# A change to a kernel

A Trainium2 kernel in raw Bass. Each change is traced through the code before it is run; then its result is given, and at the end why.

## The inputs

From the reference program:

~~~python
D_MODEL = 1024
BATCH = 1
SEQ = 2048
DEPTH = 1
MLA_HEADS = 8
MLA_Q_RANK = 256
MLA_KV_RANK = 128
MLA_NOPE_DIM = 64
MLA_ROPE_DIM = 32
MLA_QK_DIM = MLA_NOPE_DIM + MLA_ROPE_DIM
MLA_V_DIM = 64
MLA_WIDTH = MLA_HEADS * MLA_V_DIM
DSA_HEADS = 8
DSA_KV_HEADS = 2
DSA_HEAD_DIM = 64
DSA_WIDTH = DSA_HEADS * DSA_HEAD_DIM
DSA_ROT_DIM = DSA_HEAD_DIM // 4
IDX_HEADS = 8
IDX_DIM = 32
IDX_ROT_DIM = IDX_DIM // 4
INDEX_TOPK_MAX = 256
ROPE_THETA = 500000.0
Q_BLOCK = 128
NORM_EPS = 1e-6
IN_SPLITS = (
    MLA_Q_RANK, MLA_KV_RANK, MLA_ROPE_DIM, MLA_WIDTH,
    DSA_HEADS * DSA_HEAD_DIM, DSA_KV_HEADS * DSA_HEAD_DIM,
    DSA_KV_HEADS * DSA_HEAD_DIM, DSA_WIDTH,
    IDX_HEADS * IDX_DIM, IDX_DIM, IDX_HEADS,
    D_MODEL, D_MODEL,
)
D_IN = sum(IN_SPLITS)
N_MIXERS = 4
EPS = 1e-6
NEG = -1e30
BIG = 1e30
T5_BUCKETS = 32
T5_MAX_DIST = 128
ATTN_HEADS = 16
HEAD_DIM = D_MODEL // ATTN_HEADS
KV_HEADS = 4
GQA = ATTN_HEADS // KV_HEADS
SWA_WINDOW = 128
RWKV_HEAD = 64
def setup_inputs(seed=0):
    out = dict(first_inputs(seed))
    for name, value in second_inputs(seed + 1).items():
        if name != "x":
            out[name + "_2"] = value
    return out
def setup_inputs(seed=0):
    import zlib
    import numpy as np
    out = dict(_drawn_inputs(seed))
    spreads = {}
    factors = {'norm_gain': 8.0,
     'b_merge': 8.0,
     'mla_q_norm': 8.0,
     'mla_kv_norm': 8.0,
     'mla_q_gain': 8.0,
     'mla_k_gain': 8.0,
     'dsa_q_gain': 8.0,
     'dsa_k_gain': 8.0,
     'norm_g_2': 5.798,
     'a_sinks_2': 64.0}
    for name, (base, spread) in spreads.items():
        noise = np.random.default_rng([zlib.crc32(name.encode()), seed]).standard_normal(out[name].shape)
        drawn = base * np.exp(spread * noise) if base else spread * noise
        out[name] = __import__('jax').numpy.asarray(drawn.astype(out[name].dtype))
    for name, factor in factors.items():
        out[name] = (out[name] * factor).astype(out[name].dtype)
    return out
~~~

## The kernel

This version passes the check below. Parts that the changes do not touch are left out, as marked.

~~~python
import math
from contextlib import ExitStack
import numpy as np
import concourse.bass as bass
from concourse import mybir
from concourse.alu_op_type import AluOpType as ALU
F32 = mybir.dt.float32
F32R = mybir.dt.float32r
BF16 = mybir.dt.bfloat16
I32 = mybir.dt.int32
ACT = mybir.ActivationFunctionType
AX = mybir.AxisListType
P = 128
T = 2048
NT = T // P
D = 1024
KD = D // P
GT = 512
# ... lines 19 to 22 left out
HD = 64
KV = 2
# ... lines 25 to 32 left out
WH, WKV, WG = 16, 4, 4
# ... lines 34 to 37 left out
    def __init__(self, nc):
        self.nc, self.live = nc, []
# ... lines 40 to 44 left out
    def end_stage(self):
        self.nc.clear_and_free_semaphores(self.live)
        self.nc.all_engine_barrier()
        self.live = []
class Space:
    def __init__(self, nc, *ranges):
        self.nc, self.ranges = nc, [list(r) for r in ranges]
    def __call__(self, name, shape, dtype=F32):
        size = -(-math.prod(shape[1:]) * (2 if dtype == BF16 else 4) // 32) * 32
        for r in self.ranges:
            if r[1] - r[0] >= size:
                r[0] += size
                return self.nc.alloc_sbuf_tensor_at(name, shape, dtype, offset=r[0] - size)
        raise ValueError(f"no room for {name}")
# ... lines 59 to 91 left out
def stage_front(nc, sem, ident, a, h_dram, qkT, qbT, kbT, qiT, kiT, va, vb, wi, bias, mla):
# ... lines 93 to 99 left out
    with ExitStack() as c:
        sb = lambda n, s, d=F32: c.enter_context(nc.sbuf_tensor(f"b_{n}", s, d))
# ... lines 102 to 112 left out
        ch = sb("ch", [P, 3, P], F32R)
# ... lines 114 to 119 left out
        junk = sb("junk", [P, D], BF16)
# ... lines 121 to 129 left out
        ss, ms, sd, rs = (sb(n, [P, NT]) for n in ("ss", "ms", "sd", "rs"))
# ... lines 131 to 139 left out
        raw = [qk[:].rearrange("p a n -> p (a n)")[:, x * D:(x + 1) * D] for x in range(3)] + [
            sq[:, x * D:(x + 1) * D] for x in range(2)]
        slots = len(raw)
# ... lines 143 to 148 left out
        w_in = sem("b_w_in", n_raw)
        x_in, h_stored = sem("b_x_in", 2), sem("b_h_stored", 2)
# ... lines 151 to 162 left out
        rows = lambda t: slice(t * P, (t + 1) * P)
# ... lines 164 to 169 left out
        def is_turned(eng, use):
            eng.wait_ge(turned, ring[use] + 1)
# ... lines 172 to 400 left out
        def _(dve):
# ... lines 402 to 411 left out
            def turn(use):
# ... lines 413 to 415 left out
                if kind == "X":
                    dve.wait_ge(x_hi, 2 * t + j + 1)
                    for x in range(4):
                        k = 4 * j + x
                        last = nc.vector.scalar_tensor_tensor(
# ... lines 421 to 427 left out
                else:
                    z = place(t, j)
                    dve.wait_ge(t_hi, z + 1)
                    for r0, x0, x1 in turned_parts(j):
                        last = nc.vector.tensor_tensor(tl[0:r0, z % S, x0:x1], src[0:r0, x0:x1],
# ... lines 433 to 532 left out
        def _(pool):
# ... lines 534 to 592 left out
            def gains(t):
# ... lines 594 to 596 left out
                for n in range(2):
                    x = heads(t)[:, H * n:H * n + H]
                    last = g.tensor_tensor(x, x, qk_gain[:, n].unsqueeze(1).broadcast_to([P, H, QK]), ALU.mult)
# ... lines 600 to 709 left out
class Attention:
# ... lines 711 to 731 left out
    def sync_unit(self, sp, n): ...
# ... lines 733 to 735 left out
def schedule(units, behind, lead, output_late, batched):
    steps, late = [], []
    blocks = 0
    for n in range(len(units) + behind):
        m = n - behind
        s_steps = []
        if n < len(units):
            for s in range(4):
                keys = units[n]["keys"][s]
# ... lines 745 to 774 left out
def stage_attention(nc, sem, tag, ident, layer, space):
    units = layer.units
    R, S = layer.depth, layer.split_ring
    steps = schedule(units, R - 1, layer.lead, layer.output_late,
                     layer.batched)
    n_b = [sum(len(u["blocks"]) for u in units[:n]) for n in range(len(units) + 1)]
    A = layer.score_banks
# ... lines 782 to 784 left out
    with ExitStack() as c:
        sb = lambda n, s, d=F32: space(f"{tag}_{n}", s, d)
        probs = [layer.place_probs(space, r) for r in range(R)]
# ... lines 788 to 796 left out
        lower = sb("lower", [HD, GT])
        ot = sb("ot", [HD, 2, GT])
        p_s = c.enter_context(nc.psum_tensor(f"{tag}_p_s", [P, A, GT], F32))
        p_t = c.enter_context(nc.psum_tensor(f"{tag}_p_t", [P, B, GT], F32))
        p_o = c.enter_context(nc.psum_tensor(f"{tag}_p_o", [P, 2, GT], F32))
        scored, moved, shifted, exped, turned, hi_done, lo_done, multiplied, inverted, inv_turned, spread_done, weighed, out_done = (
            sem(f"{tag}_{n}") for n in ("scored", "moved", "shifted", "exped", "turned", "hi_done",
                                        "lo_done", "multiplied", "inverted", "inv_turned", "spread_done",
                                        "weighed", "out_done"))
        stored, lowered = sem(f"{tag}_stored", 2), sem(f"{tag}_lowered")
# ... lines 807 to 813 stand in the diff
            ahead = layer.ahead
            for n in range(ahead):
                layer.load(sp, n)
            for n in range(len(units)):
                if n + ahead < len(units):
                    layer.load(sp, n + ahead)
                if n >= 1:
                    sp.wait_ge(out_done, n)
                    sp.dma_start(layer.store(n - 1), ot[:, (n - 1) % 2]).then_inc(stored[(n - 1) % 2], 16)
                layer.sync_unit(sp, n)
            n = len(units) - 1
            sp.wait_ge(out_done, n + 1)
            sp.dma_start(layer.store(n), ot[:, n % 2]).then_inc(stored[n % 2], 16)
            for p in range(2):
                sp.wait_ge(stored[p], 16 * len(range(p, len(units), 2)))
            layer.sync_end(sp)
        @block.tensor
        def _(pe):
# ... lines 832 to 864 left out
            for step in steps:
                if step[0] == "S":
                    _, n, s, ch, k0, w, last = step
# ... lines 868 to 897 left out
        def _(dve):
            layer.dve_start(dve)
            i = 0
            for step in steps:
                if step[0] == "S":
                    _, n, s, ch, k0, w, last = step
# ... lines 904 to 1004 left out
class Mla(Attention):
    scale = QK ** -0.5
    tag = "mla"
    def __init__(self, nc, qkT, va, oT, bias_job, at, lo_odd):
        self.nc, self.qkT, self.va, self.oT, self.bias_job, self.at = nc, qkT, va, oT, bias_job, at
        self.of = [(h, NG - 1 - g if h % 2 else g) for h in range(H) for g in range(NG)]
        self.units = [dict(keys=[P * (NG * g + s + 1) for s in range(4)],
                           blocks=[(j, max(0, j - 4 * g)) for j in range(4 * g + 4)])
                      for _, g in self.of]
        pairs = {("hi", 0): at, ("hi", 1): at + 7 * H_HALF // 4, ("lo", 0): at + H_HALF, ("lo", 1): lo_odd}
        self.q, self.k = ([[nc.alloc_sbuf_tensor_at(f"mla_{x}_{half}{p}", [QK, T], F32R,
                                                    offset=pairs[half, p] + H_HALF // 8 * z) for p in range(2)]
                           for half in ("hi", "lo")] for z, x in enumerate("qk"))
        self.v = nc.alloc_sbuf_tensor_at("mla_v", [P, 2, NT, P], F32R, offset=at + H_HALF // 4)
        self.first_in = [nc.alloc_semaphore(name=f"mla_first_in{g}") for g in range(NG)]
    def place_probs(self, space, r):
        return self.nc.alloc_sbuf_tensor_at(f"mla_probs{r}", [P, 4, T], F32,
                                            offset=self.at + (5 * r + 2) * H_HALF // 4 - r * H_HALF // 2)
    def setup(self, nc, sem, space, sems):
        sb = lambda n, s, d=F32: space(f"mla_{n}", s, d)
        self.sems = sems
# ... lines 1026 to 1040 left out
    def sync_unit(self, sp, n):
        if n % NG == 2 and n // NG < self.bias_job.pieces:
            self.bias_job.store(sp, n // NG)
        if n == NG * (H - 3):
            self.index_in.load_first(sp)
        if n == NG * (H - 1):
            sp.wait_ge(self.sems["multiplied"], self.sems["n_b"][n])
            self.index_in.load_h(sp, 0)
# ... lines 1049 to 1053 left out
    def load_unit(self, sp, n):
        h, g = n // NG, n % NG
        p = h % 2
        if h == 0:
            at, blocks = slice(g * GT, (g + 1) * GT), slice(4 * g, 4 * g + 4)
            done = self.first_in[g]
# ... lines 1060 to 1065 left out
        for half in range(2):
# ... lines 1067 to 1094 left out
WIDE = 2 * GT
# ... lines 1096 to 1100 left out
H_HALF = NT * KD * P * 4
# ... lines 1102 to 1108 left out
    keys = lambda t: P * (t + 1)
# ... lines 1110 to 1114 left out
    steps, given = [("W", 0), ("W", 1)], 0
# ... lines 1116 to 1131 left out
        before, after = tiles[n - 1] if n else None, tiles[n - 2] if n >= 2 else None
# ... lines 1133 to 1143 left out
        done = 0
# ... lines 1145 to 1158 left out
class IndexInputs:
    def __init__(self, nc, space, at, qiT, kiT, wi, h_dram, w_in, b_merge):
        self.nc, self.qiT, self.kiT, self.wi, self.h_dram, self.w_in, self.b_merge = (
            nc, qiT, kiT, wi, h_dram, w_in, b_merge)
        self.hT = [nc.alloc_sbuf_tensor_at(f"i_hT_{n}", [P, NT, KD, P], F32R, offset=at + H_HALF * x)
                   for x, n in enumerate(("hi", "lo"))]
        sb = lambda n, s, d=F32: space(f"i_{n}", s, d)
        self.q = sb("q", [P, 2, H, P], F32R)
        self.k = sb("k", [P, T], F32R)
        self.w = sb("w", [P, NT, H])
        self.bias_m = sb("bias_m", [P, 16])
        self.ws = sb("ws", [P, KD, P])
        self.k_in, self.bias_in, self.w_loaded = (nc.alloc_semaphore(name=f"i_{n}")
                                                  for n in ("k_in", "bias_in", "w_loaded"))
        self.q_in, self.h_in = ([nc.alloc_semaphore(name=f"i_{n}{x}") for x in range(count)]
                                for n, count in (("q_in", 2), ("h_in", NG)))
    def load_h(self, sp, g):
        s = slice(4 * g, 4 * g + 4)
        for half in range(2):
            sp.dma_start(self.hT[half][:, s].rearrange("p t k n -> p t (k n)").bitcast(F32), self.h_dram[half, :, s])\
                .then_inc(self.h_in[g], 16)
    def load_w(self, sp, n):
        c0 = gate_chunks()[n][0]
        sp.dma_start(self.ws[:], self.w_in[:, c0:c0 + P].rearrange("(k p) n -> p k n", p=P))\
            .then_inc(self.w_loaded, 16)
# ... lines 1184 to 1189 left out
    def load_first(self, sp):
        self.load_w(sp, 0)
        self.load_q(sp, 0, self.q_in[0])
        sp.dma_start(self.w[:], self.wi.rearrange("(t p) h -> p t h", p=P)).then_inc(self.k_in, 16)
        for r in range(4):
            sp.dma_start(self.k[IDX * r:IDX * (r + 1)].bitcast(F32), self.kiT[r % 2]).then_inc(self.k_in, 16)
        self.load_q(sp, 1, self.q_in[1])
        sp.dma_start(self.bias_m[:], self.b_merge.rearrange("(j p) -> p j", p=P),
                     allow_slow_non_contiguous=True).then_inc(self.bias_in, 16)
def stage_index(nc, sem, ident, given, space, mask, gates, after):
    with ExitStack() as c:
        sb = lambda n, s, d=F32: space(f"i_{n}", s, d)
# ... lines 1202 to 1228 left out
        p_s = c.enter_context(nc.psum_tensor("i_p_s", [P, 2, WIDE], F32))
        p_l = c.enter_context(nc.psum_tensor("i_p_l", [P, GT], F32))
        p_g = c.enter_context(nc.psum_tensor("i_p_g", [P, 3, GT], F32))
        stored, w_hi, w_split, filled, evacuated = (
            sem(f"i_{n}") for n in ("stored", "w_hi", "w_split", "filled", "evacuated"))
# ... lines 1234 to 1241 left out
        tiles = index_tiles()
# ... lines 1243 to 1309 left out
        def _(act):
            act.wait_ge(bias_in, 16)
            n = 0
            for step in steps:
# ... lines 1314 to 1321 left out
                elif step[0] == "H":
                    _, t, i = step
                    x, keys = place[t], P * (t + 1)
# ... lines 1325 to 1349 left out
        def _(pool):
            nc.gpsimd.iota(steps8[:], pattern=[[1, 8]], base=0, channel_multiplier=0,
                           allow_small_or_imprecise_dtypes=True).then_inc(consts, 1)
            def fix(t):
                keys = P * (t + 1)
# ... lines 1355 to 1367 left out
            def mask_future(t):
                keys = P * (t + 1)
# ... lines 1370 to 1399 left out
        def _(dve):
# ... lines 1401 to 1405 left out
            for step in steps:
# ... lines 1407 to 1415 left out
                x, keys = place[t], P * (t + 1)
# ... lines 1417 to 1489 left out
class Dsa(Attention):
    scale = HD ** -0.5
    tag = "dsa"
    def __init__(self, nc, qbT, kbT, vb, mask, oT, early, late):
        self.nc, self.qbT, self.kbT, self.vb, self.mask, self.oT = nc, qbT, kbT, vb, mask, oT
        self.k_hi = early("dsa_k_hi", [P, KV, T], F32R)
        self.q = early("dsa_q", [P, 2, H, P], F32R)
        self.m = early("dsa_mask", [P, 2, T], BF16)
        self.k_lo = late("dsa_k_lo", [P, KV, T], F32R)
        self.v = late("dsa_v", [P, NT, KV, P], F32R)
        self.q_in, self.m_in, self.kv_in = ([nc.alloc_semaphore(name=f"dsa_{n}{x}") for x in range(count)]
                                            for n, count in (("q_in", 2), ("m_in", 2), ("kv_in", 2)))
        self.units = [dict(keys=[P * (t + 1)] * 4, blocks=[(j, 0) for j in range(t + 1)])
                      for t in range(NT) for g in range(KV)]
    def setup(self, nc, sem, space, sems):
        self.sems = sems
# ... lines 1506 to 1512 left out
        for x, at in enumerate(self.pieces):
# ... lines 1514 to 1516 left out
    def load_keys(self, sp, x, dst, half):
        at = self.pieces[x]
        src = self.kbT[half].rearrange("(g d) t -> d g t", d=HD)[:, :, at]
        for rows in (slice(0, HD), slice(HD, P)):
            sp.dma_start(dst[rows, :, at].bitcast(F32), src).then_inc(self.kv_in[x], 16)
    def load(self, sp, n):
# ... lines 1523 to 1525 left out
        sp.wait_ge(self.sems["moved"], self.sems["n_s"][KV * (t - 1)])
        self.load_queries(sp, t)
    def load_queries(self, sp, t):
        at, keys = slice(t * P, (t + 1) * P), P * (t + 1)
        for half in range(2):
# ... lines 1531 to 1533 left out
        sp.dma_start(self.m[:, t % 2, 0:keys], self.mask[at, 0:keys]).then_inc(self.m_in[t % 2], 16)
    def wait_scores(self, pe, n):
        t = n // KV
        pe.wait_ge(self.q_in[t % 2], 32 * (t // 2 + 1))
# ... lines 1538 to 1543 stand in the diff
        t, g = n // KV, n % KV
        q = self.q[:, t % 2, 4 * g + s]
        self.nc.tensor.matmul(out, q, self.k_hi[:, g, k0:k0 + w], start=True, stop=False)
        return self.nc.tensor.matmul(out, q, self.k_lo[:, g, k0:k0 + w], start=False, stop=True)
    def bias(self, n, s, k0, w):
        return self.m[:, n // KV % 2, k0:k0 + w]
    def values(self, n, j):
        return self.v[:, j, n % KV]
    def store(self, n):
        t, g = n // KV, n % KV
        rows = self.oT[g * 4 * HD:(g + 1) * 4 * HD, t * P:(t + 1) * P]
# ... lines 1555 to 1565 left out
class BiasJob:
    pieces = 4
    def __init__(self, nc, ctx, one_hot, table, spread):
        self.nc, self.one_hot, self.table, self.spread = nc, one_hot, table, spread
        self.row = ctx.enter_context(nc.sbuf_tensor("t_row", [WH, 3 * P], F32))
    def start(self, sem, ctx, ps):
        sb = lambda n, s: ctx.enter_context(self.nc.sbuf_tensor(f"t_{n}", s, F32))
# ... lines 1573 to 1591 left out
        self.stored = sem("t_stored")
# ... lines 1593 to 1600 left out
CHUNKS = 3
# ... lines 1602 to 1619 left out
class FinalInputs:
    def __init__(self, nc, at, band, w_z, hT, oT):
        self.w_z, self.hT, self.oT, self.gain = w_z, hT, oT, band.gain
        self.zh, self.zl = (nc.alloc_sbuf_tensor_at(f"f_z{half}", [P, KD, D], F32R, offset=at + 2 * BAND_W * x)
                            for x, half in enumerate("hl"))
        self.hs = nc.alloc_sbuf_tensor_at("f_hs", [P, 2, 2, KD, 2 * P], F32R, offset=at + 4 * BAND_W)
        self.x = nc.alloc_sbuf_tensor_at("f_x", [P, 2, D], F32, offset=at + 6 * BAND_W)
        self.a = nc.alloc_sbuf_tensor_at("f_a", [P, KD, 2 * P], F32, offset=at + 6 * BAND_W + 8192)
        self.z_in = [nc.alloc_semaphore(name=f"f_z_in{k}") for k in range(KD)]
        self.h_in = [nc.alloc_semaphore(name=f"f_h_in{x}") for x in range(2)]
        self.a_in = nc.alloc_semaphore(name="f_a_in")
# ... lines 1631 to 1633 left out
        for half in range(2):
# ... lines 1635 to 1639 left out
def stage_banded(nc, sem, ident, x1, rs, band, spread, hT, oT, at, final):
# ... lines 1641 to 1646 left out
    ring = {use: r for r, use in enumerate(uses)}
    with ExitStack() as c:
        space = Space(nc, (at + 6 * BAND_W + 8192, nc.sbuf_usable_end))
        sb = lambda n, s, d=F32: space(f"win_{n}", s, d)
        wh, wl, xt, gain, sink, x_in, const_in = (band.wh, band.wl, band.xt, band.gain, band.sink, band.x_in,
                                                  band.const_in)
# ... lines 1653 to 1669 stand in the diff
        inv = sb("inv", [P, 3, 4])
        p_p = c.enter_context(nc.psum_tensor("win_p_p", [P, 2, GT], F32))
        p_t = c.enter_context(nc.psum_tensor("win_p_t", [P, 3, GT], F32))
        p_s = c.enter_context(nc.psum_tensor("win_p_s", [P, 2, 2, 2 * P], F32))
        p_o = c.enter_context(nc.psum_tensor("win_p_o", [P, GT], F32))
        w_in_done = sem("win_w_in", KD // 2)
        x_stored, stored = (sem(f"win_{n}", 2) for n in ("x_stored", "stored"))
        z_hi, z_lo = sem("win_z_hi"), sem("win_z_lo")
        released = sem("win_released", 3)
        (bias_in, w_hi, w_split, x_hi, projected, k_dup, v_hi, q_hi, evacuated, turned, k_hi,
         scored, moved, shifted, sink_shifted, exped, p_hi, multiplied, summed, inverted, x_normed, normed, lowered,
         out_done) = (
            sem(f"win_{n}") for n in
            ("bias_in", "w_hi", "w_split", "x_hi", "projected", "k_dup", "v_hi", "q_hi",
             "evacuated", "turned", "k_hi", "scored", "moved", "shifted", "sink_shifted", "exped", "p_hi",
# ... lines 1685 to 1694 stand in the diff
        def is_turned(eng, use):
            eng.wait_ge(turned, ring[use] + 1)
        @block.sync
        def _(sp):
            def load_x(t):
                if t >= 2:
                    is_turned(sp, ("X", t - 2, 1))
                band.load_x(sp, t)
            for n in range(KD // 2):
                sp.dma_start(raw[n], band.w_qkv[late * KD // 2 + n]).then_inc(w_in_done[n], 16)
            z_after = {52: (0, 1), 58: (2,), 59: (3, 4), 60: (5,), 61: (6, 7)}
            for m in range(2 * WKV + UNITS):
# ... lines 1707 to 1710 left out
                if u >= 0:
                    t, g = divmod(u, WKV)
                    sp.wait_ge(out_done, u + 1)
                    sp.dma_start(oT[g * 4 * HD:(g + 1) * 4 * HD, t * P:(t + 1) * P].rearrange("(h d) t -> d h t", d=HD),
                                 ot[0:HD, u % 2].rearrange("p (h t) -> p h t", t=P)).then_inc(stored[u % 2], 16)
# ... lines 1716 to 1782 left out
        def _(pe):
# ... lines 1784 to 1800 left out
            def project(t, ch, part):
# ... lines 1802 to 1808 left out
                for k in (2 * part, 2 * part + 1):
                    if t == 0 and ch == late:
                        pe.wait_ge(w_split, k + 1)
                    last = mm3(nc.tensor, p_p[:, use % 2], (xh[:, t % 2, k], xl[:, t % 2, k]),
                               (wh[ch][:, k], wl[ch][:, k]), start=k == 0, stop=k == KD - 1)
                if part == 3:
                    last.then_inc(projected, 1)
            def score(u):
# ... lines 1817 to 1836 stand in the diff
                pe.wait_ge(normed, u + 1)
                if r >= 3:
                    pe.wait_ge(released[r % 3], r // 3)
                for x in range(4):
                    last = nc.tensor.transpose(p_t[:, r % 3, x * P:(x + 1) * P],
                                               probs[:, u % 3, x, j * P:(j + 1) * P], ident[:])
                last.then_inc(turned, 1)
            def values(u):
                t, g = divmod(u, WKV)
                blocks = [(1, t % 4)] if t == 0 else [(0, (t - 1) % 4), (1, t % 4)]
                pe.wait_ge(evacuated, CHUNKS * t + 1)
                if u >= 1:
                    pe.wait_ge(out_done, u)
# ... lines 1850 to 1872 left out
        def _(act):
            def evacuate(t, ch):
                use = CHUNKS * t + ch
                act.wait_ge(projected, use + 1)
# ... lines 1877 to 1883 stand in the diff
                    last.then_inc(k_dup, 1)
                    if t >= 4:
                        act.wait_ge(multiplied, WKV * (t - 2))
# ... lines 1887 to 1894 stand in the diff
                kind, t, j = use
                r = ring[use]
                src = p_t[:, r % 3].rearrange("p (a t) -> p a t", t=P)
                if kind == "Q" and j % 2:
                    return
                is_turned(act, use)
                if kind == "X":
                    if t >= 2:
                        act.wait_ge(projected, CHUNKS * (t - 1))
                        act.wait_ge(x_stored[t % 2], 32 * (t // 2))
                    nc.scalar.activation(xh[:, t % 2, 4 * j:4 * j + 4], src, ACT.Copy).then_inc(x_hi, 1)
# ... lines 1906 to 1912 stand in the diff
                    nc.scalar.activation(qT[:, 4 * j:4 * j + 4], src, ACT.Copy).then_inc(released[r % 3], 1)
            def round_probs(u, j):
                r, z = ring["B", u, j], block_index(u, j)
                is_turned(act, ("B", u, j))
                if u >= 2:
                    act.wait_ge(multiplied, u - 1)
                nc.scalar.activation(th[:, z % 3], p_t[:, r % 3].rearrange("p (a t) -> p a t", t=P),
                                     ACT.Copy).then_inc(p_hi, 1)
            def exponentials(u, half):
# ... lines 1922 to 1927 left out
                for x in (2 * half, 2 * half + 1):
                    y = probs[:, u % 3, x, first_key(u):]
                    nc.scalar.activation(y, y, ACT.Exp, bias=shift[:, u % 3, x:x + 1], scale=BAND_SCALE,
# ... lines 1931 to 1939 stand in the diff
            def round_z(k):
                if k == 0:
                    act.wait_ge(projected, CHUNKS * NT)
                act.wait_ge(final.z_in[k], 16)
                nc.scalar.activation(final.zh[:, k], final.x[:, k % 2], ACT.Copy,
                                     scale=gain[:, k:k + 1]).then_inc(z_hi, 1)
            for k in range(KD):
                act.wait_ge(w_in_done[k // 2], 16)
                nc.scalar.activation(wh[late][:, k], raw_of(k), ACT.Copy, scale=gain[:, k:k + 1]).then_inc(w_hi, 1)
# ... lines 1949 to 1964 left out
        def _(dve):
            def evacuate(t, ch):
# ... lines 1967 to 1971 left out
                else:
                    dve.wait_ge(q_hi, 2 * t + ch)
                    src, hi, lo = p, qs[:, ch - 1, :, 0:HD], qs[:, ch - 1, :, HD:P]
                nc.vector.tensor_tensor(lo, src.rearrange("p (h d) -> p h d", d=HD), hi.bitcast(F32),
                                        ALU.subtract).then_inc(evacuated, 1)
            def turn(use):
# ... lines 1978 to 1980 left out
                done = released[r % 3]
                if kind == "X":
                    s = slice(4 * j, 4 * j + 4)
                    dve.wait_ge(x_hi, 2 * t + j + 1)
                    nc.vector.tensor_tensor(xl[:, t % 2, s], src, xh[:, t % 2, s].bitcast(F32),
# ... lines 1986 to 1993 stand in the diff
                        dve.wait_ge(scored, 2 * (WKV * (t - 1) + j) + 2)
                    nc.vector.tensor_copy(qT[:, 4 * j:4 * j + 4], src).then_inc(done, 1)
            def split_probs(u, j):
                r, z = ring["B", u, j], block_index(u, j)
                dve.wait_ge(p_hi, z + 1)
                nc.vector.tensor_tensor(tl[:, z % 3], p_t[:, r % 3].rearrange("p (a t) -> p a t", t=P),
                                        th[:, z % 3].bitcast(F32), ALU.subtract).then_inc(released[r % 3], 1)
            def largest(u):
                g, k0 = u % WKV, first_key(u)
# ... lines 2003 to 2021 left out
                    dve.wait_ge(normed, u - 2)
                nc.vector.reciprocal(inv[:, u % 3], total[:, u % 3]).then_inc(inverted, 1)
            def join(u):
# ... lines 2025 to 2031 stand in the diff
            nc.vector.tensor_scalar(sink8[:], sink[:], 1 / BAND_SCALE, None, ALU.mult)
            dve.drain()
            def split_z(k):
                dve.wait_ge(z_hi, k + 1)
                nc.vector.scalar_tensor_tensor(out=final.zl[:, k], in0=final.x[:, k % 2], scalar=gain[:, k:k + 1],
                                               in1=final.zh[:, k].bitcast(F32), op0=ALU.mult,
                                               op1=ALU.subtract).then_inc(z_lo, 1)
            for k in range(KD):
                dve.wait_ge(w_hi, k + 1)
                nc.vector.scalar_tensor_tensor(out=wl[late][:, k], in0=raw_of(k), scalar=gain[:, k:k + 1],
                                               in1=wh[late][:, k].bitcast(F32), op0=ALU.mult,
                                               op1=ALU.subtract).then_inc(w_split, 1)
# ... lines 2044 to 2061 left out
BAND_W = 16384
class BandInputs:
    def __init__(self, nc, ctx, at, x1, gain, sinks, w_qkv):
        self.x1, self.gain_dram, self.sinks, self.w_qkv = x1, gain, sinks, w_qkv
        self.gain = ctx.enter_context(nc.sbuf_tensor("win_gain", [P, KD], F32))
        self.sink = ctx.enter_context(nc.sbuf_tensor("win_sink", [P, WH], F32))
        self.wh, self.wl = ([nc.alloc_sbuf_tensor_at(f"win_w{half}{ch}", [P, KD, GT], F32R,
                                                     offset=at + BAND_W * (2 * ch + x)) for ch in range(CHUNKS)]
                            for x, half in enumerate("hl"))
        self.xt = nc.alloc_sbuf_tensor_at("win_xt", [P, 2, D], F32, offset=at + 2 * CHUNKS * BAND_W)
        self.const_in = nc.alloc_semaphore(name="win_const_in")
        self.x_in = [nc.alloc_semaphore(name=f"win_x_in{x}") for x in range(2)]
    def load_consts(self, sp):
        sp.dma_start(self.gain[:], self.gain_dram).then_inc(self.const_in, 16)
# ... lines 2076 to 2092 stand in the diff
        wh = sb("wh", [P, KD, D], F32R)
        wl = sb("wl", [P, KD, D], F32R)
# ... lines 2095 to 2109 stand in the diff
                                    "a_lo", "filled", "added", "squared", "meaned", "rooted"))
# ... lines 2111 to 2117 stand in the diff
        def halves_of(n):
            if n < KD:
                return tuple(y[:, n].rearrange("p x k f -> p (x k f)") for y in (bh, bl))
            return wh[:, n - KD], wl[:, n - KD]
        @block.sync
        def _(sp):
# ... lines 2124 to 2138 stand in the diff
                    sp.wait_ge(summed, 2 * n - 2)
                for y in range(2):
                    r = 1024 * (y + 1) + 2 * q * P
                    sp.dma_start(m[:, n % 2, y], gates[r:r + 2 * P].rearrange("(f p) t -> p f t", p=P)[:, :, tok(g)])\
                        .then_inc(m_in[n % 2], 16)
            def load_x(t):
                if t >= 2:
                    sp.wait_ge(stored[t % 2], 16 * (t // 2))
                    sp.wait_ge(squared, t - 1)
                sp.dma_start(x[:, t % 2], residual[rows(t), :]).then_inc(x_in[t % 2], 16)
            def store(t):
                sp.wait_ge(added, t + 1)
# ... lines 2151 to 2163 stand in the diff
                if n < KD + 6:
                    load_m(n - KD + 2)
            band.load_consts(sp)
# ... lines 2167 to 2169 left out
            for g in range(2, n_groups + 1):
# ... lines 2171 to 2174 left out
                if g == n_groups:
                    sp.wait_ge(o_lo, 2 * n_groups)
# ... lines 2177 to 2289 left out
        def _(dve):
# ... lines 2291 to 2314 left out
            def add(t):
# ... lines 2316 to 2362 left out
def stage_final(nc, sem, given, x1, w_out, final_gain, out, at):
    GO = 2 * P
    n_groups = T // GO
    BANKS = KD // 2
    with ExitStack() as c:
        space = Space(nc, (at + 6 * BAND_W + 16384, nc.sbuf_usable_end))
        sb = lambda n, s, d=F32: space(f"f_{n}", s, d)
# ... lines 2370 to 2376 left out
        junk = sb("junk", [P, D], BF16)
# ... lines 2378 to 2380 left out
        w_in = sem("f_w_in", KD)
        r_in, stored = (sem(f"f_{n}", 2) for n in ("r_in", "stored"))
# ... lines 2383 to 2387 left out
        rows = lambda t: slice(t * P, (t + 1) * P)
        raw = [x[:, 0], x[:, 1], f_gain[:]]
        slots = len(raw)
# ... lines 2391 to 2503 left out
        def _(dve):
# ... lines 2505 to 2509 left out
            def add(t):
# ... lines 2511 to 2537 left out
def program(nc, a, out):
    with ExitStack() as c:
        sem = Sems(nc)
        dram = lambda n, *s, d=F32: nc.dram_tensor(f"scratch_{n}", s, d).ap()
        gates = dram("gates", 3072, T)
# ... lines 2543 to 2547 left out
        oaT, obT = dram("oaT", H * HD, T), dram("obT", H * HD, T)
        x1 = dram("x1", T, D)
        h2T, o2T = dram("h2T", 2, P, KD, T), dram("o2T", WH * HD, T)
        spread = dram("spread", WH, P, 3 * P)
        ident = c.enter_context(nc.sbuf_tensor("ident", [P, P], F32))
        rs = c.enter_context(nc.sbuf_tensor("rs_2", [P, NT], F32))
        with ExitStack() as c1:
            bias = BiasJob(nc, c1, a["one_hot"], a["t5_table_2"], spread)
            at, end = -(-nc.sbuf_base // 64) * 64, nc.sbuf_usable_end
# ... lines 2557 to 2560 left out
            mla = Mla(nc, qkT, va, oaT, bias, at, kept)
            mla.index_in = index_in
            stage_front(nc, sem, ident, a, h_dram, qkT, qbT, kbT, qiT, kiT, va, vb, wi, bias, mla)
            sem.end_stage()
            stage_attention(nc, sem, "mla", ident, mla, Space(nc, (kept + H_HALF // 4, end)))
            sem.end_stage()
        piece = H_HALF // 4
        dsa = Dsa(nc, qbT, kbT, vb, mask, obT, Space(nc, (at, at + piece), (at + H_HALF, at + H_HALF + piece)),
# ... lines 2569 to 2584 stand in the diff
        stage_final(nc, sem, final, x1, a["a_w_out_2"][0], a["final_g_2"], out[0], at)
        sem.end_stage()
def front_layouts(given):
    by_part = lambda x, n: np.ascontiguousarray(x.reshape(n, P).T)
    w = given["w_in"][0]
    packed = np.zeros((3, KD, P, GT), w.dtype)
    for part, (columns, _) in enumerate(PARTS):
        for c0, n, at in columns:
            packed[part, :, :, at:at + n] = w[:, c0:c0 + n].reshape(KD, P, n)
# ... lines 2594 to 2603 left out
_INS = ["x", "positions", "norm_gain", "w_in", "b_merge", "mla_q_norm", "mla_w_uq", "mla_kv_norm",
# ... lines 2605 to 2607 left out
def kernel(**inputs):
# ... lines 2609 to 2611 left out
    given = {name: np.ascontiguousarray(inputs[name]) for name in _INS}
# ... lines 2613 to 2623 left out
~~~

## The check

Each version is built for the chip and then run in the instruction-level simulator with its race detector on. The run must end, and the outputs must be finite and agree with the reference within bounds. A version can fail by a data race, a semaphore race, a deadlock, NaN or inf, wrong values, a read of memory that it has not written, or a refusal by the build. The simulator fills memory that was never written with NaN and refuses most reads of bytes that still belong to an earlier tile.

## Change 1, to the kernel above

~~~diff
--- before.py
+++ after.py
@@ -807,7 +807,7 @@
         n_s = [sum(-(-k // GT) for u in units[:n] for k in u["keys"]) for n in range(len(units) + 1)]
         output_read = weighed if layer.packed else out_done
         layer.setup(nc, sem, space, dict(exped=exped, inverted=inverted, multiplied=multiplied, moved=moved,
-                                            lo_done=lo_done, n_b=n_b, n_s=n_s))
+                                            lo_done=lo_done, n_b=n_b, n_s=n_s, stored=stored))
         block = c.enter_context(nc.Block())
         @block.sync
         def _(sp):
@@ -1538,6 +1538,11 @@
         if n in (0, 4 * KV):
             pe.wait_ge(self.kv_in[n // (4 * KV)], 16 * 5)
     def wait_values(self, pe, n): ...
+    def sync_unit(self, sp, n):
+        if n == 4 * KV:
+            for p in range(2):
+                sp.wait_ge(self.sems["stored"][p], 16 * KV)
+            self.merge_in.load_first(sp)
     def wait_bias(self, dve, n, s):
         dve.wait_ge(self.m_in[n // KV % 2], 16 * (n // KV // 2 + 1))
     def scores(self, out, n, s, k0, w):
@@ -1653,17 +1658,17 @@
         xh = sb("xh", [P, 2, KD, P], F32R)
         xl = sb("xl", [P, 2, KD, P], F32R)
         b = sb("bias", [P, WH, 2 * P])
-        kd = sb("kd", [P, WKV, 2, HD])
         qs = sb("qs", [P, 2, KD, P], F32R)
         qT = sb("qT", [P, WH, P], F32R)
-        kh = sb("kh", [P, WKV, 3, P], F32R)
-        kl = sb("kl", [P, WKV, 3, P], F32R)
+        kd = qs[:, 0, 0:WKV].bitcast(F32).rearrange("p g (a d) -> p g a d", a=2)
+        kh = sb("kh", [P, WKV, 4, P], F32R)
+        kl = sb("kl", [P, WKV, 4, P], F32R)
         v = sb("v", [P, 4, WKV, P], F32R)
         probs = sb("probs", [P, 3, 4, 2 * P])
         th = sb("th", [P, 3, 4, P], F32R)
         tl = sb("tl", [P, 3, 4, P], F32R)
         ot = sb("ot", [P, 2, GT])
-        lower = sb("lower", [P, 2, GT])
+        lower = sb("lower", [P, GT])
         sink8 = sb("sink8", [P, WH])
         maxes, shift, sink_arg, e_sink, sums, total = (
             sb(n, [P, 3, 4]) for n in ("maxes", "shift", "sink_arg", "e_sink", "sums", "total"))
@@ -1685,10 +1690,10 @@
              "multiplied", "summed", "inverted", "x_normed", "normed", "lowered", "out_done"))
         block = c.enter_context(nc.Block())
         last_slot, late = 12 * NT + 2, CHUNKS - 1
-        raw = [probs[:, x].rearrange("p h k -> p (h k)") for x in range(3)] + [
-            x[:].rearrange("p a n -> p (a n)") for x in (ot, lower)]
+        raw = [probs[:, x].rearrange("p h k -> p (h k)") for x in range(3)] + [ot[:].rearrange("p a n -> p (a n)")]
         raw_of = lambda k: raw[k // 2][:, k % 2 * GT:(k % 2 + 1) * GT]
         tile_of = lambda u: u // WKV
+        slots_of = lambda t: ([3] if t >= 3 else []) + [0] if t % 3 == 0 else [t % 3]
         first_key = lambda u: P if tile_of(u) == 0 else 0
         def free(eng, use):
             eng.wait_ge(released[ring[use] % 3], ring[use] // 3 + 1)
@@ -1817,20 +1822,15 @@
                 t, g = divmod(u, WKV)
                 free(pe, ("K", t, 0))
                 free(pe, ("Q", t, g))
-                tiles = [t % 3] if t == 0 else [(t - 1) % 3, t % 3]
+                keys, slots = (slice(P, 2 * P), slice(0, 1)) if t == 0 else (
+                    slice(0, 2 * P), slice((t - 1) % 3, (t - 1) % 3 + 2))
                 for half in range(2):
                     if u >= 1:
                         pe.wait_ge(moved, 4 * (u - 1) + 2 * half + 2)
                     for x in (2 * half, 2 * half + 1):
-                        q, out = qT[:, 4 * g + x], p_s[:, half, x % 2]
-                        if len(tiles) == 2 and tiles[1]:
-                            nc.tensor.matmul(out, q, kh[:, g, tiles[0]:tiles[1] + 1], start=True, stop=False)
-                            last = nc.tensor.matmul(out, q, kl[:, g, tiles[0]:tiles[1] + 1], start=False, stop=True)
-                            continue
-                        for y, slot in enumerate(reversed(tiles)):
-                            part = out[:, P - y * P:2 * P - y * P]
-                            nc.tensor.matmul(part, q, kh[:, g, slot], start=True, stop=False)
-                            last = nc.tensor.matmul(part, q, kl[:, g, slot], start=False, stop=True)
+                        q, out = qT[:, 4 * g + x], p_s[:, half, x % 2, keys]
+                        nc.tensor.matmul(out, q, kh[:, g, slots], start=True, stop=False)
+                        last = nc.tensor.matmul(out, q, kl[:, g, slots], start=False, stop=True)
                     last.then_inc(scored, 1)
             def turn_probs(u, j):
                 r = ring["B", u, j]
@@ -1877,7 +1877,7 @@
                 p = p_p[:, use % 2]
                 if ch == 0:
                     if t >= 1:
-                        is_turned(act, ("K", t - 1, 0))
+                        is_turned(act, ("Q", t - 1, 1))
                     keys = p[:, 0:4 * HD].rearrange("p (g d) -> p g d", d=HD)
                     for copy in range(2):
                         last = nc.scalar.activation(kd[:, :, copy], keys, ACT.Copy)
@@ -1887,8 +1887,10 @@
                     nc.scalar.activation(v[:, t % 4, :, 0:HD], p[:, 4 * HD:].rearrange("p (g d) -> p g d", d=HD),
                                          ACT.Copy).then_inc(v_hi, 1)
                     return
-                if t >= 1:
-                    is_turned(act, ("Q", t - 1, 2 * ch - 1))
+                if ch == 1:
+                    is_turned(act, ("K", t, 0))
+                elif t >= 1:
+                    is_turned(act, ("Q", t - 1, 3))
                 nc.scalar.activation(qs[:, ch - 1, :, 0:HD], p.rearrange("p (h d) -> p h d", d=HD),
                                      ACT.Copy).then_inc(q_hi, 1)
             def turn(use):
@@ -1906,7 +1908,9 @@
                 elif kind == "K":
                     if t >= 3:
                         act.wait_ge(scored, 2 * WKV * (t - 1))
-                    nc.scalar.activation(kh[:, :, t % 3], src, ACT.Copy).then_inc(k_hi, 1)
+                    for slot in slots_of(t):
+                        last = nc.scalar.activation(kh[:, :, slot], src, ACT.Copy)
+                    last.then_inc(k_hi, 1)
                 else:
                     if t >= 1:
                         act.wait_ge(scored, 2 * (WKV * (t - 1) + j) + 2)
@@ -1931,9 +1935,9 @@
                                          accum_out=sums[:, u % 3, x:x + 1]).then_inc(exped, 1)
             def lower_half(u):
                 act.wait_ge(multiplied, u + 1)
-                if u >= 2:
-                    act.wait_ge(out_done, u - 1)
-                nc.scalar.activation(lower[0:HD, u % 2], p_o[HD:P], ACT.Copy).then_inc(lowered, 1)
+                if u >= 1:
+                    act.wait_ge(out_done, u)
+                nc.scalar.activation(lower[0:HD], p_o[HD:P], ACT.Copy).then_inc(lowered, 1)
             turn(("X", 0, 0))
             turn(("X", 0, 1))
             act.wait_ge(const_in, 32)
@@ -1986,8 +1990,9 @@
                                             ALU.subtract).then_inc(done, 1)
                 elif kind == "K":
                     dve.wait_ge(k_hi, t + 1)
-                    nc.vector.tensor_tensor(kl[:, :, t % 3], src, kh[:, :, t % 3].bitcast(F32),
-                                            ALU.subtract).then_inc(done, 1)
+                    for slot in slots_of(t):
+                        last = nc.vector.tensor_tensor(kl[:, :, slot], src, kh[:, :, slot].bitcast(F32), ALU.subtract)
+                    last.then_inc(done, 1)
                 elif j % 2:
                     is_turned(dve, use)
                     if t >= 1:
@@ -2025,7 +2030,7 @@
                 dve.wait_ge(lowered, u + 1)
                 if u >= 2:
                     dve.wait_ge(stored[u % 2], 16 * (u // 2))
-                nc.vector.tensor_tensor(ot[0:HD, u % 2], p_o[0:HD], lower[0:HD, u % 2], ALU.add).then_inc(out_done, 1)
+                nc.vector.tensor_tensor(ot[0:HD, u % 2], p_o[0:HD], lower[0:HD], ALU.add).then_inc(out_done, 1)
             for use in (("X", 0, 0), ("X", 0, 1)):
                 turn(use)
             dve.wait_ge(const_in, 32)
@@ -2076,17 +2081,42 @@
         sp.dma_start(self.sink[:], self.sinks.partition_broadcast(P)).then_inc(self.const_in, 16)
     def load_x(self, sp, t):
         sp.dma_start(self.xt[:, t % 2], self.x1[t * P:(t + 1) * P, :]).then_inc(self.x_in[t % 2], 16)
-def stage_merge(nc, sem, oaT, obT, gates, w_branch, w_out, residual, out, rs, at, band):
+class MergeInputs:
+    def __init__(self, nc, at, oaT, obT, gates, w_branch):
+        self.sources, self.gates, self.w_branch = (oaT, obT), gates, w_branch
+        self.o, self.gate = (nc.alloc_sbuf_tensor_at(f"m_{n}", [P, 2, 4, 2 * P], F32, offset=at + 8192 * x)
+                             for x, n in enumerate(("o", "gate")))
+        self.x = nc.alloc_sbuf_tensor_at("m_x", [P, 2, D], F32, offset=at + 16384)
+        self.junk = nc.alloc_sbuf_tensor_at("m_junk", [P, D], F32, offset=at + 24576)
+        self.raw = [self.x[:, 0], self.x[:, 1], self.junk[:]]
+        self.o_in = [nc.alloc_semaphore(name=f"m_o_in{x}") for x in range(2)]
+        self.w_in = [nc.alloc_semaphore(name=f"m_w_in{x}") for x in range(2 * KD)]
+    def load_o(self, sp, g, y):
+        at = slice(g * 2 * P, (g + 1) * 2 * P)
+        sp.dma_start(self.o[:, y], self.sources[y].rearrange("(k p) t -> p k t", p=P)[:, :, at])\
+            .then_inc(self.o_in[y], 16)
+        sp.dma_start(self.gate[:, y], self.gates[y * 512:(y + 1) * 512].rearrange("(k p) t -> p k t", p=P)[:, :, at])\
+            .then_inc(self.o_in[y], 16)
+    def load_branch(self, sp, n):
+        sp.dma_start(self.raw[n % len(self.raw)], self.w_branch[n]).then_inc(self.w_in[n], 16)
+    def load_first(self, sp):
+        self.load_branch(sp, 0)
+        for y in range(2):
+            self.load_o(sp, 0, y)
+        for n in range(1, len(self.raw)):
+            self.load_branch(sp, n)
+def stage_merge(nc, sem, given, gates, w_out, residual, out, rs, at, band):
     GO = 2 * P
     n_groups = T // GO
     KO = 4
     with ExitStack() as c:
-        space = Space(nc, (at, nc.sbuf_usable_end))
+        space = Space(nc, (at, at + 5 * BAND_W), (at + 6 * BAND_W, at + 11 * BAND_W), (at + 5 * BAND_W, at + 6 * BAND_W),
+                      (at + 11 * BAND_W + 28672, nc.sbuf_usable_end))
+        o, gate, x, junk, raw, o_in, w_in = (given.o, given.gate, given.x, given.junk, given.raw, given.o_in,
+                                             given.w_in)
         sb = lambda n, s, d=F32: space(f"m_{n}", s, d)
         bh = sb("bh", [P, KD, 2, KO, P], F32R)
         bl = sb("bl", [P, KD, 2, KO, P], F32R)
-        o = sb("o", [P, 2, KO, GO])
-        gate = sb("gate", [P, 2, KO, GO])
         oh = sb("oh", [P, 2, KO, GO], F32R)
         ol = sb("ol", [P, 2, KO, GO], F32R)
         m = sb("m", [P, 2, 2, 2, GO])
@@ -2095,15 +2125,12 @@
         merged = sb("merged", [P, KD, GO])
         ah = sb("ah", [P, KD, GO], F32R)
         al = sb("al", [P, KD, GO], F32R)
-        x = sb("x", [P, 2, D])
-        junk = sb("junk", [P, D])
         ss, ms, sd = (sb(n, [P, NT]) for n in ("ss", "ms", "sd"))
         p_b = c.enter_context(nc.psum_tensor("m_p_b", [P, 4, 2, GO], F32))
         p_y = c.enter_context(nc.psum_tensor("m_p_y", [P, 2, 2, GT], F32))
-        w_in = sem("m_w_in", 2 * KD)
         n_band = 2 * KD // 2
         band_in, band_hi, band_lo = sem("m_band_in", n_band), sem("m_band_hi"), sem("m_band_lo")
-        o_in, m_in, x_in, stored = (sem(f"m_{n}", 2) for n in ("o_in", "m_in", "x_in", "stored"))
+        m_in, x_in, stored = (sem(f"m_{n}", 2) for n in ("m_in", "x_in", "stored"))
         (w_hi, w_lo, gated, o_hi, o_lo, branched, weighed, summed, a_hi, a_lo, filled, added, squared, meaned,
          rooted) = (
             sem(f"m_{n}") for n in ("w_hi", "w_lo", "gated", "o_hi", "o_lo", "branched", "weighed", "summed", "a_hi",
@@ -2111,7 +2138,6 @@
         block = c.enter_context(nc.Block())
         rows = lambda t: slice(t * P, (t + 1) * P)
         tok = lambda g: slice(g * GO, (g + 1) * GO)
-        raw = [x[:, 0], x[:, 1], junk[:]]
         slots = len(raw)
         band_raw = [y.rearrange("p k t -> p (k t)") for y in (o[:, 0], o[:, 1], gate[:, 0], gate[:, 1])]
         band_part = lambda n: band_raw[n // 2 % 4][:, n % 2 * GT:(n % 2 + 1) * GT]
@@ -2124,15 +2150,14 @@
             def load_w(n):
                 if n >= slots:
                     sp.wait_ge(w_lo, n - slots + 1)
-                src = w_branch[n] if n < KD else w_out[rows(n - KD), :]
-                sp.dma_start(raw[n % slots], src).then_inc(w_in[n], 16)
+                if n < KD:
+                    given.load_branch(sp, n)
+                else:
+                    sp.dma_start(raw[n % slots], w_out[rows(n - KD), :]).then_inc(w_in[n], 16)
             def load_o(g):
-                for y, src in enumerate((oaT, obT)):
-                    if g >= 1:
-                        sp.wait_ge(o_lo, 2 * g - 1 + y)
-                    sp.dma_start(o[:, y], src.rearrange("(k p) t -> p k t", p=P)[:, :, tok(g)]).then_inc(o_in[y], 16)
-                    sp.dma_start(gate[:, y], gates[y * 512:(y + 1) * 512].rearrange("(k p) t -> p k t", p=P)
-                                 [:, :, tok(g)]).then_inc(o_in[y], 16)
+                for y in range(2):
+                    sp.wait_ge(o_lo, 2 * g - 1 + y)
+                    given.load_o(sp, g, y)
             def load_m(n):
                 g, q = divmod(n, 4)
                 if n >= 2:
@@ -2151,13 +2176,11 @@
                 sp.dma_start(out[rows(t), :], x[:, t % 2]).then_inc(stored[t % 2], 16)
             def load_band(n):
                 sp.dma_start(band_raw[n % 4], band.w_qkv[n]).then_inc(band_in[n], 16)
-            load_w(0)
-            load_o(0)
             load_m(0)
-            for n in range(1, KD):
+            load_m(1)
+            for n in range(slots, KD):
                 load_w(n)
-                if n == 3:
-                    load_m(1)
+                if n == slots:
                     load_o(1)
             for n in range(KD, 2 * KD):
                 load_w(n)
@@ -2569,16 +2592,18 @@
                   Space(nc, (at + piece, at + 2 * piece), (at + H_HALF + piece, at + H_HALF + 2 * piece)))
         stage_index(nc, sem, ident, index_in, Space(nc, (kept, end)), mask, gates, dsa)
         sem.end_stage()
-        stage_attention(nc, sem, "dsa", ident, dsa,
-                        Space(nc, (at + 2 * piece, at + H_HALF), (at + H_HALF + 2 * piece, end)))
-        sem.end_stage()
         w_in, qkv = a["a_w_in_2"][0], (WH + 2 * WKV) * HD
         band_space = c.enter_context(ExitStack())
         band = BandInputs(nc, band_space, -(-(nc.sbuf_base + 128) // 64) * 64, x1, a["norm_g_2_p"], a["a_sinks_2"][0],
                           a["w_qkv_p"])
         at = -(-nc.sbuf_base // 64) * 64
+        merge_in = MergeInputs(nc, at + 11 * BAND_W, oaT, obT, gates, a["w_branch_p"])
         final = FinalInputs(nc, at, band, w_in[:, qkv:qkv + D], h2T, o2T)
-        stage_merge(nc, sem, oaT, obT, gates, a["w_branch_p"], a["w_out"][0], a["x"][0], x1, rs, at, band)
+        dsa.merge_in = merge_in
+        stage_attention(nc, sem, "dsa", ident, dsa,
+                        Space(nc, (at + 2 * piece, at + H_HALF), (at + H_HALF + 2 * piece, end)))
+        sem.end_stage()
+        stage_merge(nc, sem, merge_in, gates, a["w_out"][0], a["x"][0], x1, rs, at, band)
         sem.end_stage()
         stage_banded(nc, sem, ident, x1, rs, band, spread, h2T, o2T, at, final)
         sem.end_stage()
~~~

### Trace

**1. Hunks in order.**
- Attention: `setup` also receives `stored`.
- `Dsa.sync_unit`: at n == 8 it waits on `stored`, then calls `merge_in.load_first`.
- Banded buffers: `kd` becomes a view of `qs[:, 0, 0:4]`, `kh`/`kl` get 4 slots, `lower` gets one.
- `raw` has 4 entries, and `slots_of` is new.
- Score: one matmul pair over two adjacent slots.
- `evacuate` waits on other uses. K turns (ACT, DVE) write one or two slots. `lower_half`/`join` use one buffer.
- `MergeInputs`: o, gate, x and junk at fixed offsets, plus 18 semaphores. `stage_merge` gets four ranges and a shorter load prologue.
- `program`: band, merge and final inputs are built before the dsa stage, and `at` is reassigned there.

**2. Key slots.** `slots_of` parses as `([3]|[]) + [0]` if t % 3 == 0, else `[t % 3]`. So t=0 gives [0], t=1 [1], t=2 [2], t=3 [3, 0], t=4 [1], t=15 [3, 0]. Score reads (t-1)%3 and the next slot: t=1 reads 0,1; t=2 reads 1,2; t=3 reads 2,3; t=4 reads 0,1, where slot 0 holds tile 3; t=15 reads 2,3. Is a slot overwritten while it is read? Tile 6 writes slots 3 and 0. Their last readers are tiles 3 and 4, and `act.wait_ge(scored, 2 * WKV * (t - 1))` = 40 means tiles 0 to 4 are scored. DVE writes `kl` after `k_hi`, which follows that wait. At t=0 the output is columns 128:256 from slot 0, as many elements as the operand supplies. Two slots give 256 columns, half of one 2 KiB bank.

**3. `kd` inside `qs`.** Bytes of `qs[:, 0, 0:4]` per group: 128 words, viewed as 2 × 64. Who still reads them when `kd` is written? Q use 0 of tile t-1. ACT waits `is_turned(act, ("Q", t - 1, 1))` first, and `turned` counts in ring order. Then chunk 1 overwrites `kd` only after `is_turned(act, ("K", t, 0))`, and DVE writes the low halves after `q_hi`. The data are ordered. Could the new wait on K make a cycle through the PE order or the three-bank ring? That ring order and the PE step list are in left-out lines, so this stays undecided.

**4. `lower`, `raw`, space.** `lower_half(u)` waits `multiplied` u+1, and PE already waits `out_done` u in `values(u)`. The added ACT wait for u is therefore implied and adds no cycle. `raw`: KD//2 = 4 loads, indices 0 to 3, each 1024 words; `ot` has 2 × 512. Banded space: kd -2048, kh/kl +4096, lower -2048, net 0.

**5. Merge layout.** B = 16384.
- (at, +5B): bh 32768, bl 32768, oh 8192, ol 8192, exactly full.
- (+6B, +11B): m 8192, wh 32768, wl 32768, merged 8192, exactly full.
- (+5B, +6B): ah, al.
- o, gate, x and junk take 28672 from +11B, ending at 208896. The statistics add 192.

The old total is also 208896 + 192. `m` stays at +6B, under `band.xt`, and bh/bl stay under the band weights.

**6. Merge prologue.** The first three weight loads and o(0) came before. In the stage, load_m(0) and load_m(1) have no wait, load_w(3) waits `w_lo` 1, and load_o(1) waits `o_lo` 1 and 2. Counts per `o_in[y]` stay 32 per group. The new semaphores are outside `sem.live`, so `end_stage` does not clear them.

**7. The prefetch source.** At n = 8, SP has waited `out_done` 8 and issued stores 0 to 7. Group 0 of `obT` is columns 0:256, tiles 0 and 1, units 0 to 3, two per parity, count 32. The DMA page of the Trainium skill warns that a shared semaphore can be filled by a later DMA. Whether the reuse of `ot` orders the earlier stores exactly depends on waits in left-out lines. This is not settled here, and the destination needs a look first.

**8. `at` in `program`.** Before the change, `stage_attention` for dsa took `Space(nc, (at + 2 * piece, at + H_HALF), ...)` with the `at` computed inside `c1`. That was after `BiasJob` allocated `t_row` [16, 384] F32, 1536 bytes per partition. The new order executes `at = -(-nc.sbuf_base // 64) * 64` first, after `c1` has closed and only `win_gain` (32) and `win_sink` (64) were added. With base b after ident and rs, the old value is about b+1536 and the new one about b+96. Taking b = 576 gives 2112 and 704, so the new `at` is 1408 bytes lower. Any start of b leaves it well over 1 KiB lower, apart from 64-byte rounding.

**9. Do dsa's own tensors move with it?** No. `dsa = Dsa(...)` stands above the reassignment and keeps the old value. Its late ranges are (old+16384, old+32768), filled exactly by `dsa_k_lo` (2 × 2048 × 4 = 16384), and (old+81920, old+98304), filled exactly by `dsa_v` (16 × 2 × 128 × 4 = 16384). In numbers, `k_lo` occupies 18496 to 34880 and `v` 84032 to 100416. The attention Space now starts at 704+32768 = 33472 and at 704+98304 = 99008. It therefore overlaps the last 1408 bytes of each: `k_lo[:, 1, 1696:2048]`, and `v` blocks (14,1) in part, (15,0), (15,1).

**10. Is the overlap used?** The first allocations from that Space in `stage_attention` are `probs`, through `place_probs`. Dsa's version is in left-out lines, but whatever is placed first begins at 33472, if it fits there. A [P, 4, T] F32 ring entry of 32768 bytes fills the first range exactly, and its head is s=0, keys 0 to 351, written in every unit. The next allocation lands on the tail of `v`. `load_keys` brings the later part of `k_lo` by DMA, counted in `kv_in[1]`, which PE awaits only at unit 8: `if n in (0, 4 * KV)`. The writers of unit 0's scores have no printed wait on `kv_in[1]`, because no such wait was needed when the bytes were disjoint. So a DMA write and an engine write go to the same bytes, with no printed wait on `kv_in[1]` between them. Later, PE reads `k_lo` and `v` for tiles 13 to 15 while score and probability writes hit the same bytes, and those values are wrong too.

**11. Does anything refuse it earlier?** `Space` checks only its own ranges, and tensors placed with `alloc_sbuf_tensor_at` overlap on purpose elsewhere (`f_x` on `win_xt`). So the build is not expected to object.

**12. Weighing.** The certain fault is the moved `at`: attention scratch lies over the tails of `dsa_k_lo` and `dsa_v`. It shows first as unordered accesses in the dsa stage, before any output is compared. Wrong values would follow from the same overlap and rank second. The possible cycle of step 3 and the `stored` wait of step 7 rank below. The forecast is a data race.

Verdict before the run: it fails with a data race (chance of passing: 6 in 100).

### Result

The version read memory that it had not written, or went out of bounds.

~~~text
RuntimeError: Attempt to read data for sbuf tensor dsa_k_lo_14410 (id: 91) accessed memory that's potentially conflicting with
  - dsa_probs0_21388 (line 57, 
~~~

## Trying a fix

Steps 8 to 10 found this fault. The message names `dsa_k_lo`, placed from the old `at`, and `dsa_probs0`, allocated at line 57 in `Space`, whose first range starts from the new, lower `at`. It is cut after that. The repair builds that `Space` before `at` changes.

~~~diff
--- before.py
+++ after.py
@@ -2593,4 +2593,5 @@
         stage_index(nc, sem, ident, index_in, Space(nc, (kept, end)), mask, gates, dsa)
         sem.end_stage()
+        dsa_space = Space(nc, (at + 2 * piece, at + H_HALF), (at + H_HALF + 2 * piece, end))
         w_in, qkv = a["a_w_in_2"][0], (WH + 2 * WKV) * HD
         band_space = c.enter_context(ExitStack())
@@ -2601,6 +2602,5 @@
         final = FinalInputs(nc, at, band, w_in[:, qkv:qkv + D], h2T, o2T)
         dsa.merge_in = merge_in
-        stage_attention(nc, sem, "dsa", ident, dsa,
-                        Space(nc, (at + 2 * piece, at + H_HALF), (at + H_HALF + 2 * piece, end)))
+        stage_attention(nc, sem, "dsa", ident, dsa, dsa_space)
         sem.end_stage()
         stage_merge(nc, sem, merge_in, gates, a["w_out"][0], a["x"][0], x1, rs, at, band)
~~~

Both ranges again begin where `dsa_k_lo` and `dsa_v` end, as in the passing kernel, and `win_gain` and `win_sink` lie below the old `at`. The merge, banded and final stages keep the new one. The main risk is the prefetch destination at `at + 11 * BAND_W`: it leaves about 80 KB of the second range to attention scratch, whose total is in left-out lines. The waits of steps 3 and 7 also remain open. A pass is more likely than not. Chance of passing: 77 in 100.

The patched version passed the check.

The run bears out the cause and shows that the prefetch destination at `at + 11 * BAND_W` harmed nothing that the check sees; the patched version was not run on a chip. The patch cures the fault, adds no wait and gives up no part of the change. Where the attention scratch ends is in left-out lines, so the forecast's worry about room was a guess.

## Why change 1 failed

The stated check decides the case: most reads of bytes that belong to another tensor are refused, this one of `dsa_k_lo` among them. Before the change, the dsa tensors and the attention Space were formed from one value of `at`, so their ranges met without sharing a byte. No wait protected them, and none was needed. A chip would be harmed, by the code's own addresses: probabilities would overwrite the tail of `dsa_k_lo`. Not run.

The trace in hindsight. Steps 8 to 10 reached the cause; the class was chosen wrongly in steps 11 and 12. Step 11 says "Does anything refuse it earlier?" and looks only at `Space` and the build. It never applies the simulator's stated refusal of reads whose bytes belong to another tile, although two named tensors that are both in use on the same bytes point to that case.

Step 11's other example does not help either: deliberate overlaps can be safe where the tensors are used one after the other, with that order kept by waits or a barrier, while `dsa_k_lo` and the probabilities are both in use in the dsa stage.

Step 10 points to a race between the DMA into `k_lo` and engine writes; the run reported none before it stopped, and the placing lines it leans on are not printed. Its "keys 0 to 351, written in every unit" is false: `keys=[P * (t + 1)] * 4` gives units 0 and 1 only 128 keys and units 2 and 3 only 256. The 1408 bytes of steps 8 and 9 rest on an assumed base of 576; another base can give 1472.

The patched version keeps the waits that steps 3 and 7 ask about. Its run ended, so the cycle that step 3 feared did not arise. The check did not fault the prefetch behind `stored` of step 7 either, but the waits that would order the stores are in left-out lines. Neither was run on a chip.

To carry over. When a stage call moves past a reassignment of a base address, recompute every range formed from that name and compare it with tensors already placed from the old value. If two tensors in use share bytes, weigh the simulator's ownership refusal before a race.
